# A change to a kernel

A Trainium2 kernel in raw Bass. Each change is traced through the code before it is run; then its result is given, and at the end why.

## The inputs

From the reference program:

~~~python
D_MODEL = 2048
BATCH = 1
SEQ = 256
DEPTH = 1
EPS = 1e-6
NSA_HEAD_DIM = 128
NSA_HEADS = D_MODEL // 256
NSA_KV_GROUPS = 2
NSA_HPG = NSA_HEADS // NSA_KV_GROUPS
NSA_WIDTH = NSA_HEADS * NSA_HEAD_DIM
NSA_KV_WIDTH = NSA_KV_GROUPS * NSA_HEAD_DIM
CMP_BLOCK = 32
CMP_STRIDE = 16
SLC_BLOCK = 64
SLC_TOPK = 16
WINDOW = 512
Q_BLOCK = 128
SEL_BIG = 1e6
RWKV_HEAD_DIM = 64
RWKV_HEADS = D_MODEL // 128
RWKV_WIDTH = RWKV_HEADS * RWKV_HEAD_DIM
W_RANK = 64
A_RANK = 64
G_RANK = 160
LNX_EPS = 64e-5
NSA_COLS = NSA_WIDTH + 6 * NSA_KV_WIDTH + 3 * NSA_HEADS
RWKV_COLS = 3 * RWKV_WIDTH + W_RANK + A_RANK + G_RANK
IN_COLS = NSA_COLS + RWKV_COLS
MIX_WIDTH = NSA_WIDTH + RWKV_WIDTH
MEM_TOKENS = 256
MEM_HEADS = 4
MEM_HEAD_DIM = D_MODEL // MEM_HEADS
N_GROUPS = 4
EXPERTS_PER_GROUP = 8
N_EXPERTS = N_GROUPS * EXPERTS_PER_GROUP
TOP_K_INNER = 2
EXPERT_FF = 256
kernel_name = "hymba_nsa_rwkv7_hiermoe_layer"
~~~

The reference program's inputs, by name, type and shape:

~~~text
x: float32 [1, 256, 2048]
mem: float32 [1, 256, 2048]
ln1_g: float32 [1, 2048]
w_in: float32 [1, 2048, 5944]
cmp_pos_k: float32 [1, 32, 128]
cmp_w1_k: float32 [1, 4096, 128]
cmp_w2_k: float32 [1, 128, 128]
cmp_pos_v: float32 [1, 32, 128]
cmp_w1_v: float32 [1, 4096, 128]
cmp_w2_v: float32 [1, 128, 128]
nsa_norm_g: float32 [1, 1024]
rwkv_mu: float32 [1, 3360]
rwkv_w0: float32 [1, 1024]
rwkv_w_up: float32 [1, 64, 1024]
rwkv_a0: float32 [1, 1024]
rwkv_a_up: float32 [1, 64, 1024]
rwkv_g_up: float32 [1, 160, 1024]
rwkv_k_k: float32 [1, 1024]
rwkv_k_a: float32 [1, 1024]
rwkv_r_k: float32 [1, 16, 64]
rwkv_lnx_g: float32 [1, 1024]
rwkv_lnx_b: float32 [1, 1024]
w_out: float32 [1, 2048, 2048]
ln_mem_g: float32 [1, 2048]
ln2_g: float32 [1, 2048]
wq_mem: float32 [1, 2048, 2048]
wk_mem: float32 [1, 2048, 2048]
wv_mem: float32 [1, 2048, 2048]
wo_mem: float32 [1, 2048, 2048]
ln3_g: float32 [1, 2048]
router_group_w: float32 [1, 2048, 4]
router_group_b: float32 [1, 4]
router_expert_w: float32 [1, 2048, 32]
router_expert_b: float32 [1, 32]
moe_w_gate: float32 [1, 32, 2048, 256]
moe_w_up: float32 [1, 32, 2048, 256]
moe_w_down: float32 [1, 32, 256, 2048]
lnf_g: float32 [2048]
~~~

## The kernel

This version passes the check below. Parts that the changes do not touch are left out, as marked.

~~~python
from contextlib import ExitStack
import concourse.bass as bass
from concourse import mybir
F32 = mybir.dt.float32
F32R = mybir.dt.float32r
I32 = mybir.dt.int32
ALU = mybir.AluOpType
ACT = mybir.ActivationFunctionType
AX = mybir.AxisListType
P = 128
T, D = 256, 2048
NT = T // P
NC = D // P
# ... lines 14 to 26 left out
RW = 1024
MH, MHD = 4, 512
NGR, EPG, NE, FF = 4, 8, 32, 256
CAP = 64
# ... lines 31 to 33 left out
UC = 256
# ... lines 35 to 39 left out
class Progress:
    def __init__(self, sem, steps):
        self.sem, self.steps, self.n = sem, list(steps), 0
        self.value = {k: i + 1 for i, k in enumerate(self.steps)}
        assert len(self.value) == len(self.steps)
    def at(self, key):
        return self.sem, self.value[key]
    def mark(self, key):
        assert self.steps[self.n] == key, (self.steps[self.n], key)
        self.n += 1
        return self.sem, 1
def decoder_layer(nc, x_in, mem, ln1_g, w_in, cmp_pos_k, cmp_w1_k, cmp_w2_k, cmp_pos_v, cmp_w1_v,
# ... lines 52 to 56 left out
    with ctx:
        def sem(name):
            return ctx.enter_context(nc.semaphore(name))
# ... lines 60 to 64 left out
        def over(name, at, *dims, dtype=F32R):
            return nc.alloc_sbuf_tensor_at(name, [P, *dims], dtype, offset=arena_base + 4 * at)
        small_i = ctx.enter_context(nc.sbuf_tensor("small_i", [P, 128], I32))
        class Region:
            def __init__(self, start, end):
                self.at, self.end = start, end
            def take(self, *dims):
# ... lines 72 to 74 left out
                assert self.at + n <= self.end, (self.at, n, self.end)
                k = int(self.at >= FIXED)
                assert k or self.at + n <= FIXED
# ... lines 78 to 84 left out
        UN = NC * UC
        fixed = Region(0, FIXED)
        ring = fixed.take(RING, UN)
        hT_at = fixed.at
        hT = fixed.take(NC, T)
        concat_at = fixed.at
# ... lines 91 to 104 left out
        x_slot = over("tokens", start, NT, D, dtype=F32)
# ... lines 106 to 128 left out
        first_square_junk = over("first_square_junk", -(-r1.at // 8) * 8, NT, D, dtype=mybir.dt.bfloat16)
# ... lines 130 to 144 left out
        assert r1.at <= HI
        piece_at = [2 * UN, 2 * UN + 2 * PW, 3 * UN, 3 * UN + 2 * PW, HI + 8 * T, HI - 2 * PW - 384]
        blk = over("compress_blocks", piece_at[-1], 2, CMP, 32, dtype=F32)
        r1.at = piece_at[4] + 2 * PW
# ... lines 149 to 151 left out
        zer = over("zeros", r1.at, P)[:, :]
        r1.take(P)
        diag_at = r1.at
        dg = over("norm_diagonals", diag_at, NT, P, dtype=F32)
# ... lines 156 to 173 left out
        w1_home = (kmT.rearrange("p c t -> p (c t)"), over("compress_v_weights", sm_at, UN, dtype=F32)[:, :])
        assert sm_at + UN <= r2.at
# ... lines 176 to 178 left out
        assert r2.at <= piece_at[-1]
        HIDDEN = HI + 8 * T - hT_at
        hidden = over("hidden_parts", hT_at, HIDDEN)
        hid_lo = hidden[:, 0:NC * T].rearrange("p (c t) -> p c t", t=T)
        hid_hi = tuple(hidden[:, at:at + 8 * T].rearrange("p (c t) -> p c t", t=T) for at in (concat_at - hT_at, HI - hT_at))
        def hidden_both(c):
            apart = (HI - hT_at - 8 * T if c >= 8 else concat_at - hT_at)
            return bass.AP(hidden, c * T, [(HIDDEN, P), (apart, 2), (1, T)])
        pieces = [over(f"piece{i}", at, 2, PW) for i, at in enumerate(piece_at)]
        mem_square_junk = over("mem_square_junk", sm_at + UN, D, dtype=mybir.dt.bfloat16)[:, :]
        r3 = Region(keep2, ARENA)
        rwkv_hi = over("rwkv_outputs_hi", start, NC // 2, T)
        square_junk = over("square_junk", start + NC // 2 * T, NT, D, dtype=mybir.dt.bfloat16)
        assert start + NC * T <= nsa_end
# ... lines 193 to 199 left out
        qmT = over("memory_queries", start, NC, T, dtype=F32)
        HU = UN // 2
        entries_end = start + NC * 2 * T
        assert entries_end + NT * 2 * T <= keep2 - UN
        units_at = (keep2 - UN, 0, UN, 2 * UN, 3 * UN, concat_at, ARENA - UN, hT_at)
        expert_unit = [over(f"expert_unit{i}", at, UN, dtype=F32)[:, :] for i, at in enumerate(units_at)]
        h3 = over("h3_by_chunk", start, NC, 2, NT, P)
        hs = over("entries_by_expert", start, NC, 2 * T, dtype=F32)
        r5 = Region(x_end, ARENA - UN)
        lnp, rb = r5.take(NC), r5.take(36)
        hs_pair = over("pair_entries", -(-r5.at // 8) * 8, NC, P, dtype=F32)
# ... lines 211 to 216 left out
        r5.at = -(-r5.at // 8) * 8
        def take_over(name, *dims):
            v = over(name, r5.at, *dims)
            r5.take(*dims)
            return v
        late_square_junk = over("late_square_junk", entries_end, 2, NT, 512, dtype=mybir.dt.bfloat16)
# ... lines 223 to 225 left out
        tTs = over("hidden_turned", entries_end + 2 * NT * P, 2, 2, P, dtype=F32)
        G = over("slot_onehots", r5.at, NT, 4 * CAP, dtype=F32)
        r5.take(NT, 4 * CAP)
        Gt = over("scatter_onehots", entries_end, 2, NT, P)
        G_all = over("entry_onehots", entries_end, NT, 2 * T)
        slot_weight, half_factor, factor2 = r5.take(2), r5.take(2), r5.take(2)
        round_weights, round_pos = r5.take(NT, 3), r5.take(NT, 2)
        assert r3.at <= ARENA - 2 * UN
        def gate_up_unit(i):
            return expert_unit[i].rearrange("p (g c n) -> p g c n", g=2, n=FF)
        def down_unit(i):
            return expert_unit[i].rearrange("p (c n) -> p c n", n=D)
        def unit_of(p, kind, e):
            if p >= NPAIR - 2 and kind == 2 or p == NPAIR - 1 and kind == 1:
                return 6 * NPAIR - (6 if kind == 1 else 4 if p < NPAIR - 1 else 2) + e
            if kind == 2:
                return 6 * p + 6 + e
            return 6 * p - (2 if p else 0) + (4 if p and kind else 2 * kind) + e
        def halves_done(p, half):
            return 2 * half + p + 1 if p < 2 else 2 * p + half + 1
        def filled(u):
            return 32 * (u // NSLOT + 1) + 32 * (u >= NSLOT and u % NSLOT < 6)
        assert sorted(unit_of(p, k, e) for p in range(NPAIR) for k in range(3) for e in range(2)) == list(range(6 * NPAIR))
# ... lines 249 to 254 stand in the diff
        iota_r = r5.take(CAP)
        entry, late_entry = r5.take(2, NE), r5.take(2, NE)
        edge, base = r5.take(NE), r5.take(NE)
        gd_, ge, geq, goh = (r5.take(2, NGR) for _ in range(4))
        rmax, rtop, pg, m1, m2, e2, w1_, w2_ = (r5.take(2) for _ in range(8))
        d8, eq8, o1, o2, c8 = (r5.take(2, EPG) for _ in range(5))
        comb = r5.take(2, NPAIR, 3)
        routed, posm = r5.take(2, NE), r5.take(2, NE)
        wtie = r5.take(EPG)
        above, level_with = r5.take(2, EPG, EPG), r5.take(2, EPG, EPG)
        ahead, rank = r5.take(EPG, EPG), r5.take(2, EPG)
        osum = r5.take(2)
        ioti = small_i[:, 0:P]
        base_i = small_i[:, P // 2:P // 2 + NE]
        count_i = ctx.enter_context(nc.sbuf_tensor("visit_counts", [P, 4], I32))
        def slot(s):
            return ring[:, s, :]
        def unit_kc(s):
            return slot(s).rearrange("p (c n) -> p c n", n=UC)
# ... lines 274 to 279 left out
        banks = ctx.enter_context(nc.psum_tensor("banks", [P, 8, 512], F32))
        bank = [banks[:, i, :] for i in range(8)]
# ... lines 282 to 290 left out
        def wcols(w, c0):
            return w[:, :, c0:c0 + UC]
        units.append(("misc", win, R0 + 3 * RW))
        units.append(("misc2", win, None))
        def rkv(g):
            for j in range(3):
                units.append((("rkv", g, j), win, R0 + j * RW + g * UC))
# ... lines 298 to 313 left out
        for w, i in mem_units:
            units.append(((w, i), wkm if w == "mk" else wvm, i * UC))
# ... lines 316 to 320 left out
        index = {k: n for n, k in enumerate(keys)}
        LOOPS = (("wout", w_out[0]), ("wq", wq_mem[0]), ("wo", wo_mem[0]))
        NLU = D // UC
        NLT = NLU * len(LOOPS)
        assert NLU % 2 == 0
# ... lines 326 to 350 left out
        pool_c = Progress(sem("pool_constants"), ["warm", "clear", "ident", ("first", 0), ("first", 2), "masks", "nsa", "padded", "sums", "moe"])
# ... lines 352 to 409 left out
        dve_ml = Progress(sem("mem_lo"), range(8))
        pe_n = Progress(sem("pe_norm"), [(n, f) for n in NORMS for f in range(fills[n])])
        HT = [(h, tt) for h in range(NH) for tt in range(NT)]
        NHT = len(HT)
        pe_a = Progress(sem("pe_nsa"), ["h", "sum", "kv"] + [
            k for i in range(NHT + 2) for k in
            ([("s", i)] if i < NHT else []) + ([("t", i - 1)] if 0 < i <= NHT else [])
            + ([("o", i - 2)] if i > 1 else [])])
        dve_a = Progress(sem("dve_nsa"), ["cube", "gelu", "kcmp"] + [
            k for i in range(NHT) for k in (("m", i), ("p", i))])
        act_a = Progress(sem("act_nsa"), ["hcw", "hc", "th"] + [
            k for i in range(NHT + 2) for k in
            ([("e", i)] if i < NHT else []) + ([("t", i - 1)] if 0 < i <= NHT else [])
            + ([("o", i - 2)] if i > 1 else [])])
        pool_a = Progress(sem("pool_nsa"), ["blk"])
        pe_loop = sem("pe_loop")
        loop_full = [sem(f"loop_raw_full{i}") for i in range(2)]
# ... lines 427 to 432 stand in the diff
        def loop_source(wv_, n, i, s):
            if n == 1:
                return wv_[:, :, bass.ds((2 * i + s) * UC, UC)]
            k = NC // 2 * (s ^ (n == 0))
            return wv_[:, k:k + NC // 2, bass.ds((2 * i) * UC, WC)]
        def loop_slot(n, s):
            return unit_kc(s) if n == 1 else slot(s).rearrange("p (c n) -> p c n", n=WC)
        MEM_ORDER = [("s", 0), ("s", 1), ("t", 0), ("s", 2), ("o", 0), ("t", 1), ("s", 3), ("o", 1),
                     ("t", 2), ("t", 3), ("o", 2), ("o", 3)]
        pe_m = Progress(sem("pe_mem"), [k for w, h in MEM_ORDER
                                        for k in ([(w, h, 0), (w, h, 1)] if w == "s" else [(w, h)])])
        dve_m = Progress(sem("dve_mem"), [k for h in range(MH) for k in
                                          [("m", h, 0), ("m", h, 1), ("p", h, 0), ("p", h, 1)]])
        act_m = Progress(sem("act_mem"), [k for w, h in MEM_ORDER
                                          for k in ([("e", h, 0), ("e", h, 1)] if w == "s" else [(w, h)])])
        def score_bank(h, tt):
# ... lines 449 to 454 left out
        dve_r = Progress(sem("dve_router"), ["flat", "h3lo", "goh", "chosen", "routed", "gd", "all0", "all", "base", "posm", "m2", "ovi", "weights"])
        act_r = Progress(sem("act_router"), [("h3hi", i) for i in range(NLU // 2)] + ["flat", "ge", "e2"])
# ... lines 457 to 474 left out
        SRC_NA, SRC_N2, SRC_MEM = 1, 5, 13
# ... lines 476 to 496 left out
        def value_unit(n, i):
            m, half = divmod(i, 2)
            cs = slice(NC // 2 * half, NC // 2 * half + NC // 2)
            return (slot(n % 2).rearrange("p (c n) -> p c n", n=2 * UC),
                    wvm[:, cs, 2 * UC * m:2 * UC * m + 2 * UC])
# ... lines 502 to 512 left out
        def piece_half(p, part):
# ... lines 514 to 516 left out
            width = 2 * UC if keys[n][0] == "mv" else UC if keys[n][0] in TOKMAJOR else P
# ... lines 518 to 523 left out
        assert sum(GAPS2[:26]) == 8 * NC * 2 and len(GAPS2) == 3 * NHT + 3
        assert sum(GAPS2[:-1]) == 8 * MPIECES - FLUSH2
        class Filling:
            def __init__(self, gaps, at, end):
                self.gaps, self.at, self.end = iter(gaps), at, end
            def step(self):
                old, self.at = self.at, min(self.at + next(self.gaps), self.end)
                return old, self.at
# ... lines 532 to 541 left out
        def _(sp):
            def load(n):
                key, src, c0 = units[n]
                if n >= 2:
                    sp.wait_ge(piece_lo, 4 * (n - 2) + 2)
                    if n == 2:
                        sp.wait_ge(*pool_c.at(("first", 2)))
                if key == "misc2":
                    sp.dma_start(raw_unit(n)[:, :, 32:56], win[:, :, 2560:2584]).then_inc(s_gates, 16)
                    src, dst = win[:, :, R0 + 3 * RW + 256:R0 + 3 * RW + 288], raw_unit(n)[:, :, 0:32]
                elif key[0] == "mv":
                    dst, src = value_unit(n, key[1])
                else:
                    src, dst = wcols(src, c0), raw_unit(n)
                sp.dma_start(dst, src).then_inc(raw_full[n % 2], 16)
# ... lines 557 to 560 left out
            for half, landed in enumerate((s_first, raw_full[0])):
# ... lines 562 to 567 left out
            for w, r, n in rows:
                src = (rwkv_r_k[0].rearrange("(a b) d -> a (b d)", b=2) if w is None
                       else w[0].rearrange("(a b) -> a b", b=P))
                sp.dma_start(tA[r:r + n, 0, 0:P], src).then_inc(s_prm, 16)
# ... lines 572 to 579 left out
            def load_up(g):
                sp.wait_ge(*(pe_rw.at(("g", g - 1)) if g else pool_c.at(("first", 0))))
# ... lines 582 to 596 left out
            for i, (w) in enumerate((cmp_w1_k, cmp_w1_v)):
                sp.dma_start(w1_home[i].rearrange("p (l f) -> p l f", l=CMP),
                             w[0].rearrange("(l d) f -> d l f", d=HD)).then_inc(s_w1[i], 16)
            for i, w in enumerate((cmp_w2_k, cmp_w2_v)):
# ... lines 601 to 603 left out
            def load_unit(expert, kind, i, full):
                if kind < 2:
                    for gu, src in enumerate((moe_w_gate, moe_w_up)):
                        w = src[0, bass.ds(expert, 1)].rearrange("e (p c) n -> p (e c) n", p=P)
                        sp.dma_start(gate_up_unit(i)[:, gu], w[:, kind * (NC // 2):kind * (NC // 2) + NC // 2, :])\
                            .then_inc(full, 16)
                else:
                    w = moe_w_down[0, bass.ds(expert, 1)].rearrange("e (c p) n -> p (e c) n", p=P)
# ... lines 612 to 616 left out
            for n, (_, w) in enumerate(LOOPS):
# ... lines 618 to 624 left out
                def load_looped(i, s):
                    sp.wait_ge(loop_lo, 4 * i + 2 * (NLU * n + s - 1))
# ... lines 627 to 644 left out
                with sp.Fori(0, NLU // 2) as i:
# ... lines 646 to 657 left out
            def chunk_half_free(p, kind, k):
                for half in range(2):
                    if half == 0:
                        sp.wait_ge(pe_first_gu, k)
                    for e in range(2):
# ... lines 663 to 666 left out
                        for f in range(2):
                            if kind < 2:
                                c = NC // 4 * half
                                w = (moe_w_gate, moe_w_up)[f][0, 2 * p + e].rearrange("(p c) n -> p c n", p=P)
                                dst, src = gate_up_unit(i)[:, f, c:c + NC // 4], w[:, kind * (NC // 2) + c:kind * (NC // 2) + c + NC // 4, :]
                            else:
                                cs = slice(half * (D // 2), half * (D // 2) + D // 2)
                                w = moe_w_down[0, 2 * p + e].rearrange("(c p) n -> p c n", p=P)
                                dst, src = down_unit(i)[:, f, cs], w[:, f, cs]
                            sp.dma_start(dst, src).then_inc(unit_full[i], 16)
# ... lines 677 to 716 left out
            with sp.If(nov > 0):
                with sp.Fori(0, ROUNDS - 1) as r:
                    with sp.Fori(0, NPAIR) as j:
# ... lines 720 to 731 left out
        def _(pe):
            PASSES = ((0, 0), (0, 1), (1, 0))
            def hidden_x(part, c):
                return hid_lo[:, c] if part else hid_hi[c // 8][:, c % 8]
            def key_product(n, i, r):
# ... lines 737 to 748 left out
                if i == 0 and half == 0:
                    for t, (x_, w_) in enumerate(PASSES):
                        mm = pe.matmul(b[:, 0:T], w(w_), hidden_x(x_, c), start=c + t == 0, stop=c == NC - 1 and t == 2)
# ... lines 752 to 754 left out
                def with_both():
                    return pe.matmul(b.rearrange("p (a b) -> p a b", a=2), w(0), hidden_both(c), start=c == 0, stop=c == NC - 1)
                if c == 0:
                    with_both()
                mm = pe.matmul(b[:, 0:T], w(1), hid_hi[c // 8][:, c % 8], start=False, stop=False)
                if c:
                    mm = with_both()
                if r % 8 == 7:
                    mm.then_inc(piece_read, 1)
            def value_product(n, i, r):
# ... lines 765 to 776 left out
                for t, (x_, w_) in enumerate(PASSES):
                    mm = pe.matmul(bank[tt][:, :], hidden_x(x_, c)[:, tt * P:tt * P + P], piece_half(p, w_)[:, c2, :],
# ... lines 779 to 783 left out
            def product(k):
# ... lines 785 to 795 left out
                if k % 8 == 0:
                    pe.wait_ge(*(pool_c.at(("first", p)) if p in (0, 2) else (piece_lo, piece_turn(p))))
                w = pieces_of(p)
                if key == "misc2":
# ... lines 800 to 802 left out
                    for t, (x_, w_) in enumerate(PASSES):
                        mm = pe.matmul(b[0:56, 0:T], w(w_)[:, c % 4, :], hidden_x(x_, c),
# ... lines 805 to 808 left out
                if key[0] in TOKMAJOR:
                    if r == 0:
                        pe.matmul(b2(n % 2, 4), zer, bc(zer.unsqueeze(1), 4, P), start=True, stop=False)
                    half = k % 8 // 4
                    c = 4 * (p % 4) + k % 4
                    for x_, w_ in PASSES:
                        mm = pe.matmul(b[:, half * UC:half * UC + UC], hidden_x(x_, c)[:, half * P:half * P + P],
                                       w(w_)[:, k % 4, :], start=False, stop=r == 2 * NC - 1 and x_ == 1)
                else:
                    half, c = divmod(r, NC)
                    for t, (x_, w_) in enumerate(PASSES):
                        mm = pe.matmul(b[:, half * T:half * T + T], w(w_)[:, k % 8, :], hidden_x(x_, c),
# ... lines 821 to 826 left out
            def gap():
                for k in range(*filling.step()):
                    product(k)
            def norm_transpose(name, f, src, by, free, place=part):
# ... lines 831 to 833 left out
                for j in range(4):
                    c = 4 * c4 + j
                    o, rows = bank[4 + f % 4][:, j * P:j * P + P], src[:, tt, c * P:c * P + P]
# ... lines 837 to 839 left out
            def token_transpose(name, f, added, free):
                tt, c4 = part(f)
                pe.wait_ge(out_loop, added + f + 3)
# ... lines 843 to 856 left out
            def first_products(c0, passes):
                for c in range(c0, c0 + 4):
                    for x_, w_ in passes:
                        mm = pe.matmul(bank[0][:, 0:T], piece_half(0, w_)[:, c, :], hidden_x(x_, c), start=False, stop=False)
# ... lines 861 to 863 left out
            pe.matmul(b2(0, 4), zer, bc(zer.unsqueeze(1), 4, P), start=True, stop=False)
            pe.wait_ge(*pool_c.at(("first", 0)))
            pe.wait_ge(*act_h1.at(2))
            first_products(0, PASSES[0:2])
            first_transpose(6)
            pe.wait_ge(*act_h1.at(3))
            first_products(4, PASSES[0:2])
            first_transpose(7)
            first_products(0, PASSES[2:])
            first_products(4, PASSES[2:]).then_inc(piece_read, 1)
            old, new = filling.step()
            assert (old, new) == (0, 32)
# ... lines 876 to 892 left out
            def head_sums(b, src):
                for pi in range(2):
                    for tt in range(NT):
                        at = 2 * (NT * pi + tt)
                        mm = pe.matmul(bank[b][:, at:at + 2], src[:, pi, tt * P:tt * P + P], heads2, start=True, stop=True)
                return mm
            def head_spread(b, src):
                for pi in range(2):
                    for tt in range(NT):
                        o = slice(tt * P, tt * P + P)
                        mm = pe.transpose(b2(b)[:, pi, o], src[:, pi, o], ident)
                return mm
            for g in range(NGRP):
# ... lines 906 to 1007 left out
                for c in range(NCH):
                    tt, c2 = divmod(c, 2)
                    Sc = S[:, c % 2]
                    def through_inverse(c, src, **flags):
                        for pi in range(2):
                            for r, o in SIDES[pi]:
                                mm = pe.matmul(bank[4 + pi][o, CH:2 * CH], X1_[r, turned_inverse_at(5, c, pi), :], src[r, pi, :],
# ... lines 1015 to 1105 left out
            def gap2():
                for k in range(*filling2.step()):
# ... lines 1108 to 1175 left out
            pe.nop().then_inc(out_loop, 2)
            def looped_tokens(n, src, src_ready, turn=0):
                for q in range(PAIRS):
                    pe.wait_ge(out_loop, n * NLU + max(2, 2 * q))
                    for s in range(2):
                        for h in range(2):
                            pe.wait_ge(loop_lo, 4 * q + 2 * (NLU * n + s) + h + 1)
                            pe.wait_ge(src_lo, src_ready[s])
                            for half in range(2):
                                b = bank[2 * (q % 2) + half][:, :]
                                for c in range(NC // 4):
                                    cc = NC // 2 * (s ^ turn) + NC // 4 * h + c
                                    for k, (x_, y_) in enumerate(PASSES):
                                        end = s + h == 2 and c == NC // 4 - 1 and k == 2
                                        mm = pe.matmul(b, src(x_, cc)[:, half * P:half * P + P],
                                                       lspl[2 * s + h][:, y_, c * WC:c * WC + WC],
# ... lines 1192 to 1195 left out
            def turned_part(h, half, c0, passes, first=False, last=False):
                for c in range(c0, c0 + NC // 4):
                    for k, (x_, y_) in enumerate(passes):
                        at = c * UC + half * P
                        mm = pe.matmul(bank[half][:, 0:UC], lspl[h][:, y_, at:at + P], normed(x_, NC // 2 * h + c),
                                       start=first and c + k == 0, stop=last and c == NC // 2 - 1 and k == 2)
                return mm
            def looped_first(n, moved):
                for f in range(5):
                    moved(f)
                pe.wait_ge(out_loop, n * NLU + 1)
                pe.wait_ge(loop_lo, 2 * NLU * n + 1)
                pe.wait_ge(src_hi, SRC_N2 + 2)
                turned_part(0, 0, 0, PASSES[0:2], first=True)
                moved(5)
                turned_part(0, 1, 0, PASSES[0:2], first=True)
                for half in range(2):
                    turned_part(0, half, 0, PASSES[2:])
                moved(6)
                pe.wait_ge(src_hi, SRC_N2 + 4)
                for half in range(2):
                    turned_part(0, half, 4, PASSES[0:2])
                moved(7)
                for half in range(2):
                    turned_part(0, half, 4, PASSES[2:])
                pe.wait_ge(loop_lo, 2 * NLU * n + 2)
                for c0 in (0, 4):
                    pe.wait_ge(src_lo, SRC_N2 + (6 if c0 == 0 else 8))
# ... lines 1224 to 1241 stand in the diff
                        pe.wait_ge(out_loop, n * NLU + s + 1 + 2 * i)
                        for h in range(2):
# ... lines 1244 to 1255 stand in the diff
                    return over_concat[:, c, :]
                return over_hT[:, c, :] if c < NC // 2 else rwkv_hi[:, c - NC // 2, :]
            def normed(x_, c):
# ... lines 1259 to 1265 stand in the diff
                for tt in range(NT):
                    if h >= 2:
                        pe.wait_ge(*act_m.at(("e", h - 2, tt)))
                    for j in range(4):
                        mm = pe.matmul(score_bank(h, tt)[:, 0:T], qmT[:, 4 * h + j, tt * P:tt * P + P],
                                       kmT[:, 4 * h + j, :], start=j == 0, stop=j == 3)
                    mm.then_inc(*pe_m.mark(("s", h, tt)))
            def memory_transposes(h):
                pe.wait_ge(*dve_m.at(("p", h, 1)))
                if h >= 2:
                    pe.wait_ge(*act_m.at(("t", h - 2)))
                for mt in range(2):
                    for tt in range(NT):
                        mm = pe.transpose(turned_bank(h)[:, mt * T + tt * P:mt * T + tt * P + P],
                                          mp[:, h % 2, tt, mt * P:mt * P + P], ident)
                mm.then_inc(*pe_m.mark(("t", h)))
            def memory_values(h):
# ... lines 1283 to 1286 left out
                elif h >= 2:
                    pe.wait_ge(src_lo, SRC_MEM + h - 1)
# ... lines 1289 to 1301 left out
            looped_tokens(2, normed, (SRC_MEM + MH // 2, SRC_MEM + MH))
# ... lines 1303 to 1308 left out
            for f in range(8):
                token_transpose("n3", f, 2 * NLU, lambda i: dve_n.at(("n3", "out", i)))
# ... lines 1311 to 1330 left out
            for t in range(NT):
                mm = pe.matmul(both_tiles, ones, bc(upto[:, t, :].unsqueeze(1), 2, NE), start=False, stop=t == 1)
            mm.then_inc(*pe_r.mark("pos"))
            for src, at in ((routed, 0), (upto, 64)):
                for tt in range(NT):
                    mm = pe.matmul(bank[0][:, at:at + NE], ones, src[:, tt, :], start=tt == 0, stop=tt == 1)
# ... lines 1337 to 1347 left out
            def slots(g0, weights, turned, at, b, c0):
                for tt in range(NT):
                    pe.transpose(bank[turned][:, at + tt * P:at + tt * P + P], G[:, tt, g0:g0 + P], ident)
                for tt in range(NT):
                    mm = pe.matmul(bank[b][:, c0:c0 + 3], G[:, tt, g0:g0 + P], weights(tt),
                                   start=tt == 0, stop=tt == 1)
                return mm
            def pair_slots(p):
                if p == 0:
                    pe.wait_ge(*dve_r.at("weights"))
# ... lines 1358 to 1510 left out
            with pe.If(nov > 0):
                with pe.Fori(0, ROUNDS - 1) as r:
                    with pe.Fori(0, NPAIR) as j:
# ... lines 1514 to 1534 left out
        def _(act):
# ... lines 1536 to 1540 left out
            def sumsq(name, src, n, junk):
                for tt in range(NT):
                    ins = A(junk, src[:, tt, 0:n], ACT.Square, accum_out=rms_s[:, tt:tt + 1])
# ... lines 1544 to 1601 left out
            def gap():
                old, new = filling.step()
# ... lines 1604 to 1688 left out
            def gap2():
                old, new = filling2.step()
# ... lines 1691 to 1703 left out
            def values_out(n, m):
                for tt in range(NT):
                    act.wait_ge(*((piece_read, 4 * n + 4) if tt else (value_tile, m + 1)))
                    nc.scalar.copy(vm[:, tt, 2 * UC * m:2 * UC * m + 2 * UC], bank[tt][:, :])\
# ... lines 1708 to 1763 left out
                    if i > 2:
                        act.wait_ge(squared, i - 2)
                    A(junk, ya[:, tt, h * P:h * P + P], ACT.Square, accum_out=rms_p[:, tt, h:h + 1])\
                        .then_inc(squared, 1)
                    gap2()
            def loop_half(s, h):
                nc.scalar.copy(lspl[2 * s + h][:, 0, :], slot(s)[:, h * HU:h * HU + HU]).then_inc(loop_hi, 1)
            def loop_weights(at, s):
                act.wait_ge(loop_full[s], 8 * at + 16)
                for h in range(2):
                    loop_half(s, h)
            def squares(i, n):
                for tt in range(NT):
                    act.wait_ge(out_loop, n * NLU + tt + 3 + 2 * i)
                    if n and i >= 2:
                        act.wait_ge(squared, SUMMED["n2"] + NT * (i - 2) + tt + 1)
# ... lines 1780 to 1793 stand in the diff
                        squares(i, n)
                if last:
                    for i in range(PAIRS):
                        for s in range(2):
                            step(i, s, i < PAIRS - 1)
# ... lines 1799 to 1805 stand in the diff
                step(NLU // 2 - 1, 1, False)
            def tokens_hi(i):
                for tt in range(NT):
                    ins = A(h3_part(0, tt, i), x_part(tt, i), ACT.Copy)
                ins.then_inc(*act_r.mark(("h3hi", i)))
            act.wait_ge(loop_full[0], 16)
            act.wait_ge(piece_read, PIECES - 2)
            loop_half(0, 0)
            root("na")
            gap2()
            for f in range(4):
                normed_hi("na", f, c_nsa, lambda c: over_hT[:, c, :]).then_inc(src_hi, 1)
            loop_half(0, 1)
            loop_weights(0, 1)
            loop_stream(0, square_last=False)
            for f in range(8):
                normed_hi("n2", f, c_ln2, lambda c: over_concat[:, c, :]).then_inc(src_hi, 1)
            loop_weights(NLU, 1)
            squares(NLU // 2 - 1, 0)
            root("n2")
            loop_stream(1, out_copy=True)
            act.wait_ge(*dve_n.at(("n2", "factor")))
            for what, h in MEM_ORDER:
# ... lines 1829 to 1840 left out
                else:
                    act.wait_ge(*pe_m.at(("o", h)))
                    for j in range(2):
                        ins = nc.scalar.copy(over_concat[:, 4 * h + 2 * j:4 * h + 2 * j + 2, :], b2(output_banks(h)[j]))
# ... lines 1845 to 1847 left out
                if (what, h) == ("t", MH - 1):
                    act.wait_ge(loop_full[1], 16 * NLU + 16)
# ... lines 1850 to 1864 left out
            def gathered(q, first):
# ... lines 1866 to 1869 left out
                for e in range(2):
                    ins = nc.scalar.copy(hs_pair[:, o, e * CAP:e * CAP + CAP], hs[:, o, bass.ds(first[e], CAP)])
# ... lines 1872 to 1888 left out
            first = [act.value_load(base_i[0:1, e:e + 1], min_val=0, max_val=2 * T - CAP) for e in range(2)]
            for q in range(4):
                gathered(q, first)
# ... lines 1892 to 1925 left out
            with act.If(nov > 0):
                A(warmed[:, 0:2], warm, ACT.Tanh)
                with act.Fori(0, ROUNDS - 1) as r:
                    with act.Fori(0, NPAIR) as j:
# ... lines 1930 to 1949 left out
        def _(dve):
# ... lines 1951 to 1965 left out
            def scaled_rows(name, src, n):
                rms(name, n)
                for tt in range(NT):
                    ins = V.tensor_scalar(src[:, tt, 0:n], src[:, tt, 0:n], rms_r[:, tt:tt + 1], None, ALU.mult)
                ins.then_inc(*dve_n.mark((name, "scaled")))
            def normed_out(name, f, gcol):
                tt, c4 = part(f)
                dve.wait_ge(*pe_n.at((name, f)))
                g_ = prm[:, gcol + 4 * c4:gcol + 4 * c4 + 4].unsqueeze(2)
# ... lines 1975 to 2000 left out
            def gap(most=PIECES):
# ... lines 2002 to 2005 left out
                passed[0] = filling.step()[1] // 8
# ... lines 2007 to 2040 left out
            for g in range(NGRP):
# ... lines 2042 to 2059 left out
                V.tensor_copy(by_head(tI), bc(small_k.unsqueeze(2), 8, CH)).then_inc(*dve_rw.mark(("kn", g)))
# ... lines 2061 to 2094 left out
                m2_ = bc(flat(M2).unsqueeze(1).unsqueeze(1), 2, 2, P)
                def masked(dst, b, tt):
                    src = banks[:, b:b + 2, tt * T:tt * T + T].rearrange("p e (c n) -> p c e n", n=P)
                    return V.tensor_tensor(dst.rearrange("p (c e) j n -> p c e (j n)", e=2), src, m2_, ALU.mult)
# ... lines 2099 to 2104 left out
                link(V.tensor_tensor(odd_even(X[:, 0]), below, bc(M0.unsqueeze(1).unsqueeze(1), 2, NCH, CH), ALU.mult))
                V.tensor_tensor(inverse, inverse, bc(id64.unsqueeze(1), 8, CH), ALU.add)\
                    .then_inc(*dve_rw.mark(("X0", g)))
                turned = odd_even(X[:, 1])[:, 1]
                link(V.tensor_tensor(turned, b2(6, 8)[:, 0:4, :], bc(MTk[:, 0, :].unsqueeze(1), 4, CH), ALU.mult))
                V.tensor_tensor(turned, turned, bc(id64.unsqueeze(1), 4, CH), ALU.add)
# ... lines 2111 to 2115 left out
                for lv in LV:
# ... lines 2117 to 2119 left out
                    V.tensor_tensor(Ps, halves.rearrange("p e (m c) -> p e m c", c=CH),
                                    bc(id64.unsqueeze(1).unsqueeze(1), 2, NCH, CH), ALU.add).then_inc(*dve_rw.mark(("Ps", g, lv)))
# ... lines 2122 to 2154 left out
                V.tensor_copy(by_head(tC), bc(small_v.unsqueeze(2), 8, CH)).then_inc(*dve_rw.mark(("vn", g)))
# ... lines 2156 to 2180 left out
            def gap2():
# ... lines 2182 to 2188 left out
                passed2[0] = filling2.step()[1] // 8
# ... lines 2190 to 2208 left out
            for i in range(NHT + 2):
                if i < NHT:
# ... lines 2211 to 2217 left out
                    V.tensor_tensor(s2, b2(2 + i % 2)[:, :, 0:nk], bc(biasw[:, tt, 0:nk].unsqueeze(1), 2, nk), ALU.add)
# ... lines 2219 to 2236 left out
                    V.tensor_tensor(p2, p2, bc(c_[:, 1:3].unsqueeze(2), 2, nk), ALU.mult)\
                        .then_inc(*dve_a.mark(("p", i)))
                if 0 < i <= NHT:
                    gap2()
                    if i == NHT:
                        dve.wait_ge(src_hi, 1)
                        V.tensor_tensor(over_concat[:, NC // 2:, :], concatT[:, NC // 2:, :], rwkv_hi[:, :, :].bitcast(F32),
# ... lines 2244 to 2249 left out
            def loop_half(at, s, h):
                dve.wait_ge(loop_hi, 2 * at + 2 * s + h + 1)
                sl, r = lspl[2 * s + h], h * HU
                V.tensor_tensor(sl[:, 1, :], slot(s)[:, r:r + HU], sl[:, 0, :].bitcast(F32), ALU.subtract)\
                    .then_inc(loop_lo, 1)
            def loop_weights(at, s):
                for h in range(2):
                    loop_half(at, s, h)
            everything = slice(None)
            scaled_rows("na", ya, NH * HD)
            loop_half(0, 0, 0)
            for f in range(4):
                dve.wait_ge(src_hi, SRC_NA + f + 1)
                normed_lo(f, c_nsa, lambda c: over_concat[:, c, :], lambda c: over_hT[:, c, :]).then_inc(src_lo, 1)
            loop_half(0, 0, 1)
            loop_weights(0, 1)
            def tokens_lo(i, tiles=range(NT)):
                dve.wait_ge(*act_r.at(("h3hi", i)))
# ... lines 2268 to 2275 stand in the diff
                                dve.wait_ge(pe_first, i + PAIRS * (n // 2) + 1)
                            else:
                                dve.wait_ge(pe_loop, 2 * i + n * NLU + 2)
                            xs = x[:, tt, bass.ds(i * WC, WC)]
                            V.tensor_tensor(xs, xs, bank[2 * (i % 2) + tt][:, :], ALU.add).then_inc(out_loop, 1)
                    if weights:
                        loop_weights(2 * i + n * NLU + 2, s)
                if residual:
                    for i in range(PAIRS):
                        for s in range(2):
                            if last and s and i:
# ... lines 2287 to 2293 stand in the diff
                step(NLU // 2 - 1, 1, False)
            dve.wait_ge(s_x, 16)
            loop_stream(0)
            for f in range(8):
                dve.wait_ge(src_hi, SRC_N2 + f + 1)
                normed_lo(f, c_ln2, lambda c: over_hT[:, c, :], lambda c: over_concat[:, c, :]).then_inc(src_lo, 1)
            loop_weights(NLU, 1)
            rms_var("n2", D)
            link(rms_factor("n2"))
            V.tensor_scalar(query_minus, rms_r, -MHD ** -0.5, None, ALU.mult)
            V.tensor_scalar(query_factor, rms_r, MHD ** -0.5, None, ALU.mult).then_inc(*dve_n.mark(("n2", "factor")))
            dve.wait_ge(*dve_n.at(("n2", "factor")))
            loop_stream(1, residual=False)
            def output_lo(h):
                dve.wait_ge(*act_m.at(("o", h)))
                for j in range(2):
                    o = (everything, slice(4 * h + 2 * j, 4 * h + 2 * j + 2), everything)
                    ins = V.tensor_tensor(over_hT[o], b2(output_banks(h)[j]), over_concat[o].bitcast(F32), ALU.subtract)
# ... lines 2312 to 2328 left out
            loop_half(2 * NLU, 1, 0)
            output_lo(MH - 2)
            loop_half(2 * NLU, 1, 1)
# ... lines 2332 to 2350 left out
            def first_only(dst, src, top, w):
                for t in range(NT):
                    ins = V.scalar_tensor_tensor(out=dst[:, t], in0=src[:, t], scalar=top[:, t:t + 1], in1=w,
# ... lines 2354 to 2356 left out
                return TT(dst, dst, bc(rtop.unsqueeze(2), 2, w.shape[-1]), ALU.is_equal)
# ... lines 2358 to 2366 left out
            link(TT(tmp, lge, bc(goh.unsqueeze(2), 2, EPG, NGR), ALU.mult))
            link(V.tensor_reduce(d8, tmp, AX.X, ALU.add))
            other, own = (bc(d8.unsqueeze(k), 2, EPG, EPG) for k in (2, 3))
            link(TT(level_with, other, own, ALU.is_equal))
            TT(above, other, own, ALU.is_gt)
            link(TT(level_with, level_with, bc(ahead.unsqueeze(1), 2, EPG, EPG), ALU.mult))
# ... lines 2373 to 2375 left out
            for t in range(NT):
                ins = TT(routed[:, t].rearrange("p (g j) -> p g j", g=NGR), bc(goh[:, t].unsqueeze(2), NGR, EPG),
                         bc(eq8[:, t].unsqueeze(1), NGR, EPG), ALU.mult)
# ... lines 2379 to 2382 left out
            TT(gd_, lg[:, :, 0:NGR], bc(rmax.unsqueeze(2), 2, NGR), ALU.subtract).then_inc(*dve_r.mark("gd"))
# ... lines 2384 to 2389 left out
            for tt, key in enumerate(("all0", "all")):
# ... lines 2391 to 2396 left out
            def slot_numbers():
                link(TT(late_entry, entry, bc(edge.unsqueeze(1), 2, NE), ALU.is_gt))
                link(TT(posm, entry, bc(base.unsqueeze(1), 2, NE), ALU.subtract))
# ... lines 2400 to 2422 left out
            def expert_weights():
# ... lines 2424 to 2434 left out
                link(TT(c8, o1, bc(w1_.unsqueeze(2), 2, EPG), ALU.mult))
                link(TT(eq8, o2, bc(w2_.unsqueeze(2), 2, EPG), ALU.mult))
                link(TT(c8, c8, eq8, ALU.add))
                V.tensor_copy(comb[:, :, :, 0], bc(rms_r.unsqueeze(2), 2, NPAIR))
                for t in range(NT):
                    for e in range(2):
                        ins = TT(comb[:, t, :, 1 + e].rearrange("p (g j) -> p g j", g=NGR), bc(goh[:, t].unsqueeze(2), NGR, EPG // 2),
                                 bc(c8[:, t].rearrange("p (j e) -> p e j", e=2)[:, e].unsqueeze(1), NGR, EPG // 2), ALU.mult)
                ins.then_inc(*dve_r.mark("weights"))
            def pair_copied(o, first):
                for e in range(2):
                    ins = V.tensor_copy(hs_pair[:, o, e * CAP:e * CAP + CAP], hs[:, o, bass.ds(first[e], CAP)])
                return ins
            def gathered(q, first):
# ... lines 2449 to 2452 left out
                pair_copied(slice(4 * q, 4 * q + 3, 2), first).then_inc(dve_pair, 1)
# ... lines 2454 to 2486 left out
            first = [dve.value_load(base_i[0:1, e:e + 1], min_val=0, max_val=2 * T - CAP) for e in range(2)]
            for q in range(4):
                gathered(q, first)
# ... lines 2490 to 2524 left out
            with dve.If(nov > 0):
                dve.wait_ge(squared, SUMMED["nf"] - 4)
                V.tensor_copy(osum[:, 0:1], osum[:, 1:2]).then_inc(over_done, 1)
                with dve.Fori(0, ROUNDS - 1) as r:
# ... lines 2529 to 2533 left out
                    TT(late_entry, entry, bc(edge.unsqueeze(1), 2, NE), ALU.is_gt).then_inc(over_base, 1)
                    dve.wait_ge(over_base, r * 5 + 3)
                    TT(posm, entry, bc(base.unsqueeze(1), 2, NE), ALU.subtract).then_inc(over_base, 1)
                    dve.wait_ge(over_base, r * 5 + 4)
                    TT(posm, posm, late_entry, ALU.mult).then_inc(over_base, 1)
                    with dve.Fori(0, NPAIR) as j:
# ... lines 2540 to 2542 left out
                        V.tensor_copy(round_weights, comb[:, :, bass.ds(j, 1), :].rearrange("p t o c -> p t (o c)"))
                        V.tensor_copy(round_pos, posm[:, :, bass.ds(j * 2, 2)]).then_inc(over_g, 1)
                        dve.wait_ge(over_g, v * 2 + 1)
                        for tt in range(NT):
                            ins = TT(G[:, tt, 0:P].rearrange("p (e s) -> p e s", s=CAP), bc(iota_r.unsqueeze(1), 2, CAP),
                                     bc(round_pos[:, tt, :].unsqueeze(2), 2, CAP), ALU.is_equal)
                        ins.then_inc(over_g, 1)
                        pair_copied(slice(0, NC), [dve.value_load(base_i[0:1, bass.ds(j * 2 + e, 1)], min_val=0,
# ... lines 2551 to 2575 left out
        def _(pool):
# ... lines 2577 to 2592 left out
            for k, B in enumerate((2, 4, 8, 16, 32, 64)):
# ... lines 2594 to 2600 left out
            for p in (0, 2):
                link(G_.tensor_copy(piece_half(p, 0), raw_piece(p)))
                G_.tensor_tensor(piece_half(p, 1), raw_piece(p), piece_half(p, 0).bitcast(F32), ALU.subtract)\
                    .then_inc(*pool_c.mark(("first", p)))
# ... lines 2605 to 2629 left out
            for g in range(NGRP):
                def level(lv, t0, t1):
                    n = 4 * (t1 - t0)
                    a = AB[:, t0:t1].rearrange("p a b c d -> p (a b) c d")[:, :, 0, :]
                    return G_.tensor_tensor(AM[:, t0:t1].rearrange("p a b c -> p (a b) c"), a,
                                            bc(MTk[:, lv, :].unsqueeze(1), n, CH), ALU.mult)
                for tt in range(NT):
# ... lines 2637 to 2639 left out
                    link(G_.tensor_tensor(kept, source, bc(MTk[:, 0, :].unsqueeze(1), 2, CH), ALU.mult))
                    G_.tensor_tensor(kept, kept, bc(id64.unsqueeze(1), 2, CH), ALU.add)\
# ... lines 2642 to 2648 left out
            for i in range(2):
                G_.memset(blk[:, i, :, 2 * NCMP:], 0.0)
                for n in range(NG):
                    kv = kvc[:, 2 * i + n, :].rearrange("p (m r) -> p m r", r=STRIDE)
                    for lh in range(2):
                        o = blk[:, i, lh * 16:lh * 16 + 16, n * NCMP:n * NCMP + NCMP].rearrange("p l c -> p c l")
                        c0 = (c_posk, c_posv)[i] + lh * 16
                        ins = G_.tensor_tensor(o, kv[:, lh:lh + NCMP, :],
                                               bc(prm[:, c0:c0 + 16].unsqueeze(1), NCMP, 16), ALU.add)
# ... lines 2658 to 2688 left out
            def copied_pair(p):
                first = [pool.value_load(base_i[0:1, 2 * p + e:2 * p + e + 1], min_val=0, max_val=2 * T - CAP)
                         for e in range(2)]
                def copied(c0, c1):
                    for e in range(2):
                        ins = G_.tensor_copy(hs_pair[:, c0:c1, e * CAP:e * CAP + CAP], hs[:, c0:c1, bass.ds(first[e], CAP)])
# ... lines 2695 to 2726 left out
def kernel(**inputs):
# ... lines 2728 to 2737 left out
    for i, (shape, dtype) in enumerate(_OUTS):
# ... lines 2739 to 2744 left out
~~~

## The check

Each version is built for the chip and then run in the instruction-level simulator with its race detector on. The run must end, and the outputs must be finite and agree with the reference within bounds. A version can fail by a data race, a semaphore race, a deadlock, NaN or inf, wrong values, a read of memory that it has not written, or a refusal by the build. The simulator fills memory that was never written with NaN and refuses most reads of bytes that still belong to an earlier tile.

## Change 1, to the kernel above

~~~diff
--- before.py
+++ after.py
@@ -249,6 +249,8 @@
         lspl = [over(f"loop_split{i}", at, 2, HU) for i, at in
                 enumerate((2 * UN, 3 * UN, ARENA - 2 * UN, ARENA - UN))]
         over_hT, over_concat = over("act_over_hT", hT_at, NC, T), over("act_over_concat", concat_at, NC, T)
+        assert concat_at == hT_at + NC * T
+        normed_both = over("act_lo_beside_hi", hT_at, 2, NC, T)
         lnf = expert_unit[unit_of(NPAIR - 1, 0, 0) % NSLOT][:, 0:D]
         final_junk = over("final_square_junk", units_at[unit_of(NPAIR - 1, 0, 0) % NSLOT] + D, 8, 512,
                           dtype=mybir.dt.bfloat16)
@@ -427,6 +429,7 @@
         loop_hi, loop_lo = sem("loop_hi"), sem("loop_lo")
         src_hi, src_lo = sem("loop_activations_hi"), sem("loop_activations_lo")
         out_loop = sem("loop_copied")
+        queries_low = sem("mem_queries_low_sum_copied")
         pe_first = sem("pe_loop_first_tile")
         PAIRS = NLU // 2
         WC = 2 * UC
@@ -1224,18 +1227,27 @@
                     for half in range(2):
                         mm = turned_part(1, half, c0, PASSES, last=c0 == 4)
                 mm.then_inc(pe_loop, 1)
-            def looped_turned(n, src, src_ready):
+            def turned_both(s, h, half):
+                b = bank[2 * s + half]
+                for c in range(NC // 2):
+                    at, cc = c * UC + half * P, NC // 2 * h + c
+                    w = lambda y_: lspl[2 * s + h][:, y_, at:at + P]
+                    def with_both():
+                        return pe.matmul(b.rearrange("p (a b) -> p a b", a=2), w(0), normed_both[:, :, cc, :],
+                                         start=cc == 0, stop=cc == NC - 1)
+                    if cc == 0:
+                        with_both()
+                    mm = pe.matmul(b[:, 0:T], w(1), normed(0, cc), start=False, stop=False)
+                    if cc:
+                        mm = with_both()
+                return mm
+            def looped_turned(n, src_ready):
                 for s in range(1, 2):
                     pe.wait_ge(out_loop, n * NLU + s + 1)
                     for h in range(2):
                         pe.wait_ge(loop_lo, 2 * (NLU * n + s) + h + 1)
                         for half in range(2):
-                            for c in range(NC // 2):
-                                for k, (x_, y_) in enumerate(PASSES):
-                                    at = c * UC + half * P
-                                    mm = pe.matmul(bank[2 * s + half][:, 0:UC], lspl[2 * s + h][:, y_, at:at + P],
-                                                   src(x_, NC // 2 * h + c),
-                                                   start=h + c + k == 0, stop=h == 1 and c == NC // 2 - 1 and k == 2)
+                            mm = turned_both(s, h, half)
                     mm.then_inc(pe_loop, 1)
                 with pe.Fori(1, NLU // 2) as i:
                     for s in range(2):
@@ -1244,12 +1256,7 @@
                             pe.wait_ge(loop_lo, 4 * i + 2 * (NLU * n + s) + h + 1)
                             pe.wait_ge(src_lo, src_ready[h])
                             for half in range(2):
-                                b = bank[2 * s + half][:, 0:UC]
-                                for c in range(NC // 2):
-                                    for k, (x_, y_) in enumerate(PASSES):
-                                        at = c * UC + half * P
-                                        mm = pe.matmul(b, lspl[2 * s + h][:, y_, at:at + P], src(x_, NC // 2 * h + c),
-                                                       start=h + c + k == 0, stop=h == 1 and c == NC // 2 - 1 and k == 2)
+                                mm = turned_both(s, h, half)
                         mm.then_inc(pe_loop, 1)
             def mixed(x_, c):
                 if x_:
@@ -1259,7 +1266,7 @@
                 return (over_concat, over_hT)[x_][:, c, :]
             looped_tokens(0, mixed, (SRC_NA, SRC_N2), turn=1)
             looped_first(1, lambda f: token_transpose("n2", f, 0, lambda i: (src_lo, SRC_N2 + i + 1)))
-            looped_turned(1, normed, (SRC_N2 + 4, SRC_MEM))
+            looped_turned(1, (SRC_N2 + 4, SRC_MEM))
             def memory_scores(h):
                 if h == 0:
                     pe.wait_ge(out_loop, 2 + 2 * NLU)
@@ -1780,14 +1787,14 @@
                     A(late_square_junk[:, i % 2, tt, :] if n else square_junk[:, tt, bass.ds(i * WC, WC)], x[:, tt, bass.ds(i * WC, WC)], ACT.Square,
                       accum_out=rms_p[:, tt, bass.ds(i, 1)]).then_inc(squared, 1)
             def loop_stream(n, out_copy=False, last=False, square_last=True):
-                def step(i, s, weights):
+                def step(i, s, weights, first=False):
                     if out_copy or weights:
                         act.wait_ge(pe_loop, 2 * i + n * NLU + s + 1)
                     if out_copy:
                         for half in range(2):
                             ins = nc.scalar.copy(qmT[:, bass.ds(4 * i + 2 * s + half, 1), :],
                                                  bank[2 * s + half][:, 0:UC].unsqueeze(1))
-                        ins.then_inc(out_loop, 1)
+                        ins.then_inc(out_loop if first else queries_low, 1)
                     if weights:
                         loop_weights(2 * i + n * NLU + 2, s)
                     if not out_copy and s == 1 and (weights or square_last):
@@ -1799,7 +1806,10 @@
                         if i < PAIRS - 1:
                             tokens_hi(i)
                     return
-                with act.Fori(0, NLU // 2 - 1) as i:
+                if out_copy:
+                    step(0, 0, True, first=True)
+                    step(0, 1, True)
+                with act.Fori(int(out_copy), NLU // 2 - 1) as i:
                     for s in range(2):
                         step(i, s, True)
                 step(NLU // 2 - 1, 0, not last)
@@ -2268,8 +2278,16 @@
                 for tt in tiles:
                     ins = V.tensor_tensor(h3_part(1, tt, i), x_part(tt, i), h3_part(0, tt, i).bitcast(F32), ALU.subtract)
                 return ins
+            def queries_out(i, s):
+                dve.wait_ge(queries_low, 2 * i + s)
+                for half in range(2):
+                    q = qmT[:, bass.ds(4 * i + 2 * s + half, 1), :]
+                    ins = V.tensor_tensor(q, q, bank[2 * s + half][:, T:2 * T].unsqueeze(1), ALU.add)
+                ins.then_inc(out_loop, 1)
             def loop_stream(n, residual=True, last=False):
-                def step(i, s, weights):
+                def step(i, s, weights, first=False):
+                    if not residual and not first:
+                        queries_out(i, s)
                     if residual and s == 1:
                         for tt in range(NT):
                             if tt == 0:
@@ -2287,7 +2305,9 @@
                                 tokens_lo(i - 1)
                             step(i, s, i < PAIRS - 1 or (s == 0 and not last))
                     return
-                with dve.Fori(0, NLU // 2 - 1) as i:
+                step(0, 0, True, first=True)
+                step(0, 1, True)
+                with dve.Fori(1, NLU // 2 - 1) as i:
                     for s in range(2):
                         step(i, s, True)
                 step(NLU // 2 - 1, 0, not last)
~~~

### Trace

1. The hunks, in order.
 - Layout: assert `concat_at == hT_at + NC * T`; new name `normed_both` [P,2,16,256] at `hT_at`, over the bytes of `over_hT` and `over_concat`.
 - Semaphore `queries_low`.
 - PE: `turned_both` replaces three 256-column passes in `looped_turned`; banks 0 to 3 are now used over all 512 columns, and the `src` argument goes.
 - The call `looped_turned(1, (SRC_N2 + 4, SRC_MEM))`.
 - ACT `loop_stream`: the copy increments `out_loop` only when `first`, else `queries_low`; pair 0 is peeled when `out_copy`.
 - DVE: `queries_out` adds columns T:2T into `qmT` and increments `out_loop`; pair 0 is peeled in the non-residual stream.

2. Constants: T=256, UC=256, NC=16, NLU=8, PAIRS=4, HU=2048. Does the assert hold? `hT_at = fixed.at`, then `hT = fixed.take(NC, T)`, then `concat_at = fixed.at`. If `take` advances by the product of its dims, the difference is 4096. The middle of `take` is left out, but its bound `self.at + n` shows a plain advance. An offset failure would need padding, and 4096 elements offer no reason for any.

3. Which half is which? `normed` returns `(over_concat, over_hT)[x_]`, so x_=0 (high) is concat and x_=1 (low) is hT. In `normed_both`, a=0 is hT (low) and a=1 is concat (high). `with_both` therefore puts w_hi·x_lo into columns 0:256 and w_hi·x_hi into 256:512. The other matmul adds w_lo·x_hi into 0:256. Together these are the three products of PASSES, each once, so the sum of the halves is the old result.

4. Accumulation flags. For cc=0, `with_both()` has start=True and writes all 512 columns; the w(1) matmul follows with start=False and accumulates on 0:256. For cc=1 to 15, w(1) comes first and `with_both` second, both accumulating. At cc=15 `with_both` has stop=True and is returned as `mm`. Is the bank cleared twice? h=1 begins at cc=8, so start is False there. The two halves use different banks, 2s and 2s+1. The Trainium skill (PSUM) says a first matmul clears a whole bank per quadrant; only one start falls in each bank per unit, so no partial sum is lost.

5. Operand legality. Output is [P,2,256] in one 2 KiB bank, 512 fp32, which is the limit. The moving operand is [P,2,256] with a step of 4096 elements along the free dimension, partitions in dim 0. Weights are 128 columns: `at = c*256 + half*128`, largest 7*256+128+128 = 2048 = HU. `lspl` and `normed_both` are both F32R by default. Legal.

6. Who writes `normed_both` before its first read? ACT `normed_hi("n2", ...)` writes `over_concat`, and DVE `normed_lo` writes `over_hT` and increments `src_lo`. `looped_first` waits `src_lo` up to `SRC_N2 + 8` = 13 before the s=1 unit of pair 0. DVE waits `src_hi, SRC_N2 + f + 1` before each low part, so 13 covers both halves. In the loop `src_ready` is (9, 13), already met. Both regions stay unchanged until the memory outputs, which follow `pe_m`. Closed.

7. Counts on `out_loop`. The nop gives 2, and stream 0 adds 8, making 10. Stream 1: ACT's (0,0) copy makes 11. DVE `queries_out` (0,1) makes 12, (1,0) 13, (1,1) 14, through (3,1) 18. PE waits: looped_first 9, s=1 of pair 0 waits 8+2 = 10. Loop i=1,s=0 waits 8+0+1+2 = 11, the release of banks 0,1. i=1,s=1 waits 12, the release of banks 2,3 by DVE. i=2,s=0 waits 13, released by (1,0). i=3,s=1 waits 16, released by (2,1). `memory_scores(0)` waits 2+16 = 18, after the last add. All agree.

8. Counts on `queries_low`. ACT (0,1) makes 1, and DVE waits 2*0+1 = 1. (1,0) makes 2, wait 2; (2,1) makes 5, wait 5; (3,1) makes 7, wait 7. ACT's peeled steps plus `act.Fori(1, 3)` plus the two last steps visit every (i,s) once. DVE visits the same list.

9. Can two increments of `out_loop` from different engines meet the wait of 11? DVE's first is behind `queries_low` ≥ 1, which ACT raises on the copy of (0,1), after its copy of (0,0). The Trainium skill (TensorE page) calls ScalarE a strict FIFO, and the increment rides on completion of the copy. So 11 is always ACT's. At the other end, ACT's (0,0) follows `pe_loop` ≥ 9, and PE had waited on `out_loop` up to 10 in `token_transpose("n2", 7, ...)`: 0+7+3. Every DVE increment of stream 0 is in. In stream 2 only DVE increments, in its own order. No ambiguity.

10. Does the bank sharing of ACT and DVE collide? For (i,s), ACT reads both banks, then increments; DVE reads afterwards. Meanwhile ACT may read the other pair of banks for the next unit. ACT can return to the same banks only after PE refills them, and PE waits for DVE's `out_loop`. PE in banks 0,1 at i=2,s=0 needs 13, which is DVE done with (1,0). DVE and PE are in different banks whenever they overlap. Closed by the wait `n * NLU + s + 1 + 2 * i`.

11. `qmT` read-modify-write. ACT writes chunks 4i+2s+half; DVE reads them after `queries_low`. Concurrent ACT writes go to later chunks. The two DVE adds touch different chunks, so there is no read after write between them. The chunk of (0,0), 0 and 1, is complete from ACT alone, since `turned_part` accumulates all three passes into 0:UC, and DVE skips it through `first=True`. One PSUM and one SBUF input on VectorE is allowed, and the output is fp32 in SBUF.

12. Deadlock? DVE at (0,0) only runs `loop_weights(10, 0)`, needing `loop_hi` from ACT, which needs `pe_loop` 9 from `looped_first`. DVE at (0,1) waits for PE's unit (0,1), whose low weights came from `loop_weights(NLU, 1)` before the stream. DVE at (1,0) waits for PE (1,0), needing weights from DVE's step (0,0) and `out_loop` 11. DVE at (1,1) needs weights from (0,1) and `out_loop` 12, both earlier on DVE. At (3,1), weights came from (2,1). Each wait points to earlier work. In stream 1 ACT waits for `queries_out` only through PE and the weight loads.

13. Do the peeled steps change streams 0 and 2? On DVE `if residual:` runs its own Python loop and returns, so the peel is reached only for stream 1. On ACT, stream 0 has `out_copy` False, so its Fori starts at 0 as before; stream 2 returns under `last`. Weight indices `2 * i + n * NLU + 2` are 10 for pair 0, followed by 12 and 14 in the loop and 16 at the end, none twice.

14. Weighing. The riskiest new access is the DVE read of columns T:2T in a bank that PE refills; it closes on `queries_low` before it and the `out_loop` increment on its second add. Split ownership of `out_loop` closes through ACT's FIFO and `queries_low`. What remains is the unseen body of `take` and the total of semaphores, which is one more. No fault was found, so a pass is expected.

Verdict before the run: it passes the check (chance of passing: 88 in 100).

### Result

The version read memory that it had not written, or went out of bounds.

~~~text
RuntimeError: Attempt to read data for sbuf tensor act_lo_beside_hi_90 (id: 50) accessed memory that's potentially conflicting with
  - act_over_hT_88 (line 66, 
~~~

## Trying a fix

The message is about a read through `act_lo_beside_hi`, whose bytes conflict with `act_over_hT`; its list is cut, so more names may follow. The first name is the change's `normed_both`, and line 66 is the `alloc_sbuf_tensor_at` call inside `over`. Both tensors start at `hT_at`. DVE's `normed_lo` writes the low parts through `over_hT` and ACT's `normed_hi` writes the high parts through `over_concat`. No write goes through `normed_both`, yet `with_both` in `turned_both` reads it, so the bytes still belong to the other tensors. Step 6 checked the order of the writes, not their owner. The repair needs one tensor for writes and reads. Making both names views of `normed_both` supplies that everywhere, including `normed`, `mixed` and `output_lo`, and matches `hidden_both`, which reads `hidden` beside its views.

~~~diff
--- before.py
+++ after.py
@@ -249,7 +249,7 @@
         lspl = [over(f"loop_split{i}", at, 2, HU) for i, at in
                 enumerate((2 * UN, 3 * UN, ARENA - 2 * UN, ARENA - UN))]
-        over_hT, over_concat = over("act_over_hT", hT_at, NC, T), over("act_over_concat", concat_at, NC, T)
         assert concat_at == hT_at + NC * T
         normed_both = over("act_lo_beside_hi", hT_at, 2, NC, T)
+        over_hT, over_concat = normed_both[:, 0, :, :], normed_both[:, 1, :, :]
         lnf = expert_unit[unit_of(NPAIR - 1, 0, 0) % NSLOT][:, 0:D]
         final_junk = over("final_square_junk", units_at[unit_of(NPAIR - 1, 0, 0) % NSLOT] + D, 8, 512,
~~~

Every write by either old name now belongs to the tensor that `with_both` reads, at unchanged addresses and with no added space. The printed uses only index the names, which a view allows. Two risks remain: a left-out line that needs a tensor rather than a view, and ownership kept more coarsely than by bytes while `concatT` is still read. `hidden` already spans foreign bytes in the passing kernel, which speaks against the second. The traced counts agree, so a pass is likely. Chance of passing: 87 in 100.

The patched version passed the check.

The run confirms that the read is accepted once both old names are views of `normed_both`, and that the left-out lines accept views; it was not run on a chip. The patch only quiets the check: it moves no address, adds no wait, and leaves the program doing the same as before. It gives up no overlap and no part of the change. No other printed place needs mending.

## Why change 1 failed

The rule that decides the case comes from the check's statement: in most reads, this one included, bytes must be read under the tensor that wrote them, and each call of `over` declares a separate tensor, whatever its offset. Before the change PE read the n2 activations only through `normed`, under the names that the writers used.

PE has waited for `src_lo` at `SRC_N2 + 8` = 13, and DVE raises it after both parts. By the code, a chip would read the intended bytes; that is not run.

The trace in hindsight. Step 6 went wrong. It asked "Who writes `normed_both` before its first read?" and answered with writers of `over_concat` and `over_hT`, then closed on `src_lo` 13. Equal addresses and an ordered write were assumed to suffice; the name under which the bytes were written was never compared with the name read.

Printed code showed the difference: `over` allocates a tensor on every call, step 1 itself recorded a "new name", and the check refuses most reads of bytes that belong to an earlier tile. The kernel also prints the safe form for the same kind of paired operand: `hid_lo` and `hidden_both` both derive from the single tensor `hidden`, as does `hid_hi`.

Step 14 repeated the miss: its list of what remained names the body of `take` and the total of semaphores, and leaves out the owner of the bytes that `normed_both` reads. The deciding steps that hold are 3 and 4 on the products and flags, and 7 and 8 on the counts. The patched version keeps those parts and passes, which supports them in the simulator only.

To carry over. When a change adds an overlay tensor to read bytes that other names write, check that the writers and the reader are views of one allocation; matching offsets and a satisfied semaphore do not meet the simulator's ownership rule.
